# A change to a kernel

A Trainium2 kernel in raw Bass. Each change is traced through the code before it is run; then its result is given, and at the end why.

## The inputs

From the reference program:

~~~python
D_MODEL = 1024
BATCH = 1
SEQ = 1024
DEPTH = 1
CHUNK = 64
Q_BLOCK = 2 * CHUNK
D_MIX = D_MODEL
ATTN_HEADS = 8
HEAD_DIM = 64
D_ATTN = ATTN_HEADS * HEAD_DIM
D_CONV = D_MIX - D_ATTN
CONV_WIDTH = 3
N_EXPERTS = 32
TOP_K = 4
D_EXPERT = D_MODEL
SWIGLU_LIMIT = 7.0
SWIGLU_ALPHA = 1.702
MOE_BLOCK = 128
N_MOD = 6
EPS = 1e-6
SPLITS = (D_ATTN, 2 * D_ATTN, 3 * D_ATTN, 3 * D_ATTN + ATTN_HEADS,
          3 * D_ATTN + ATTN_HEADS + D_CONV, 3 * D_ATTN + ATTN_HEADS + 2 * D_CONV)
D_IN_PROJ = 3 * D_ATTN + ATTN_HEADS + 3 * D_CONV
kernel_name = "hybrid_fox_shortconv_moe_adaln"
_drawn_inputs = setup_inputs
def setup_inputs(seed: int = 0) -> dict:
    key = jax.random.key(seed)
    ks = jax.random.split(key, 20)
    L, D = DEPTH, D_MODEL
    nrm = jax.random.normal
    return {
        "x": nrm(ks[0], (BATCH, SEQ, D), jnp.float32),
        "c": nrm(ks[1], (BATCH, D), jnp.float32),
        "w_ada": nrm(ks[2], (L, D, N_MOD * D), jnp.float32) * (0.5 * D ** -0.5),
        "b_ada": nrm(ks[3], (L, N_MOD * D), jnp.float32) * 0.01,
        "norm1_w": 1.0 + 0.1 * nrm(ks[4], (L, D), jnp.float32),
        "w_in": nrm(ks[5], (L, D, D_IN_PROJ), jnp.float32) * D ** -0.5,
        "b_forget": 3.0 + 0.5 * nrm(ks[6], (L, ATTN_HEADS), jnp.float32),
        "q_norm_w": 1.0 + 0.1 * nrm(ks[7], (L, HEAD_DIM), jnp.float32),
        "k_norm_w": 1.0 + 0.1 * nrm(ks[8], (L, HEAD_DIM), jnp.float32),
        "conv_w": nrm(ks[9], (L, CONV_WIDTH, D_CONV), jnp.float32) * CONV_WIDTH ** -0.5,
        "attn_out_norm_w": 1.0 + 0.1 * nrm(ks[10], (L, D_ATTN), jnp.float32),
        "conv_out_norm_w": 1.0 + 0.1 * nrm(ks[11], (L, D_CONV), jnp.float32),
        "w_out": nrm(ks[12], (L, D_MIX, D), jnp.float32) * D_MIX ** -0.5,
        "norm2_w": 1.0 + 0.1 * nrm(ks[13], (L, D), jnp.float32),
        "w_router": nrm(ks[14], (L, D, N_EXPERTS), jnp.float32) * D ** -0.5,
        "b_router": nrm(ks[15], (L, N_EXPERTS), jnp.float32) * 0.01,
        "w_gate_up": nrm(ks[16], (L, N_EXPERTS, D, 2 * D_EXPERT), jnp.float32) * D ** -0.5,
        "b_gate_up": nrm(ks[17], (L, N_EXPERTS, 2 * D_EXPERT), jnp.float32) * 0.01,
        "w_down": nrm(ks[18], (L, N_EXPERTS, D_EXPERT, D), jnp.float32) * D_EXPERT ** -0.5,
        "b_down": nrm(ks[19], (L, N_EXPERTS, D), jnp.float32) * 0.01,
    }
def setup_inputs(seed=0):
    import zlib
    import numpy as np
    out = dict(_drawn_inputs(seed))
    spreads = {}
    factors = {'b_ada': 3.027,
     'q_norm_w': 3.563,
     'k_norm_w': 3.945,
     'b_router': 6.101,
     'b_gate_up': 29.273,
     'b_down': 35.677}
    for name, (base, spread) in spreads.items():
        noise = np.random.default_rng([zlib.crc32(name.encode()), seed]).standard_normal(out[name].shape)
        drawn = base * np.exp(spread * noise) if base else spread * noise
        out[name] = __import__('jax').numpy.asarray(drawn.astype(out[name].dtype))
    for name, factor in factors.items():
        out[name] = (out[name] * factor).astype(out[name].dtype)
    return out
~~~

## The kernel

This version passes the check below. Parts that the changes do not touch are left out, as marked.

~~~python
import math
from contextlib import ExitStack
import concourse.bass as bass
from concourse import mybir
ALU = mybir.AluOpType
ACT = mybir.ActivationFunctionType
AX_X = mybir.AxisListType.X
F32 = mybir.dt.float32
F32R = mybir.dt.float32r
BF16 = mybir.dt.bfloat16
I32 = mybir.dt.int32
U32 = mybir.dt.uint32
P = 128
EPS = 1e-6
NEG = -(2.0 ** 100)
class Chain:
    def __init__(self, eng, sem, start=0):
        self.eng, self.sem, self.start, self.n = eng, sem, start, 0
    def link(self, ins):
        ins.then_inc(self.sem, 1)
        self.n += 1
        self.eng.wait_ge(self.sem, self.start + self.n)
class Shared:
    def semaphores(self, nc):
        self.held = []
        def sem(name):
            self.held.append(nc.alloc_semaphore(name=name))
            return self.held[-1]
        self.idle = sem(f"idle{nc.next_id()}")
        return sem
    def settle(self, eng):
        eng.sem_inc(self.idle, 1)
# ... lines 33 to 35 left out
def shared(nc, ctx, a, out):
    s = Shared()
    s.T, s.D = a["x"].shape[1], a["x"].shape[2]
    s.NT, s.KT = s.T // P, s.D // P
    s.H, s.HD = a["b_forget"].shape[1], a["q_norm_w"].shape[1]
# ... lines 41 to 47 stand in the diff
        return stack.enter_context(nc.sbuf_tensor(name, shape, dt))
    s.sb = sb
    dram = lambda name, shape, dt: nc.dram_tensor(name, shape, dt).ap()
    s.q_d = dram("q_d", [2, s.DA, s.T], F32)
    s.k_d = dram("k_d", [2, s.DA, s.T], F32)
    s.v_d = dram("v_d", [s.T, s.H, 2, s.HD], F32)
    s.extq_d = dram("extq_d", [s.H, 4, s.T], F32)
    s.extk_d = dram("extk_d", [s.H, 4, s.T], F32)
    s.out = out[0, :, :]
    s.topw_d = dram("topw_d", [s.T * s.TOPK, 1], F32)
    s.xn_d = dram("xn_d", [s.T, s.D], F32)
    s.list_d = dram("list_d", [s.E * s.T, 3], I32)
    s.ident = sb("ident", [P, P], F32)
# ... lines 61 to 65 left out
    s.table = sb("table", [1, 2, s.E + 1], I32)
    s.gate2 = sb("gate2", [P, s.D], F32)
    s.mask = sb("mask", [P, P], F32R)
    s.ident_r = sb("ident_r", [P, P], F32R)
    s.psum = ctx.enter_context(nc.psum_tensor("psum", [P, 8, 512], F32))
    return s
def project_block(nc, s, a):
    T, D, NT, KT, CT, H, HD, HALF = s.T, s.D, s.NT, s.KT, s.CT, s.H, s.HD, s.HALF
    SW = 256
    PIECE = 2
    NP = KT // PIECE
    psum = s.psum
    DA, DC = s.DA, s.DC
# ... lines 79 to 103 left out
    with ExitStack() as ctx:
        def sb(name, shape, dt, stack=ctx):
            return stack.enter_context(nc.sbuf_tensor(name, shape, dt))
        sem = s.semaphores(nc)
        raw = [s.slab[:, :, i * SW:(i + 1) * SW] for i in range(2)]
        whi, wlo = ([sb("a_" + n, [P, KT, SW], F32R), held.rearrange("p a (k n) -> p (a k) n", n=SW)]
# ... lines 110 to 556 left out
def attention_block(nc, s, a):
    T, D, NT, KT, H, HD = s.T, s.D, s.NT, s.KT, s.H, s.HD
    psum = s.psum
    QB = 4
# ... lines 561 to 564 left out
    R = 4
    PW = 2048
    NPIECE = 4 * D // PW * KT
    TB, OB = 4, 7
# ... lines 569 to 576 left out
        for at, i in ((0, 6), (1, 7), (4, 8), (5, 9), (6, 10), (7, 11), (9, 12), (11, 13)):
# ... lines 578 to 595 left out
    with ExitStack() as ctx:
        def sb(name, shape, dt):
            return ctx.enter_context(nc.sbuf_tensor(name, shape, dt))
        sem = s.semaphores(nc)
# ... lines 600 to 622 left out
        with nc.Block() as block:
# ... lines 624 to 655 left out
                def fetch(r):
                    k, at = r % KT, 2 * D + r // KT * PW
                    pool.dma_start(wp[r % 2][:, :], a["w_ada"][0, k * P:(k + 1) * P, at:at + PW]).then_inc(wp_in[r % 2], 16)
# ... lines 659 to 739 left out
            def _(pe):
# ... lines 741 to 793 left out
                def fold_out(u):
# ... lines 795 to 797 left out
                    for j in range(QB):
                        mm = nc.tensor.matmul(psum[:, TB + r % 3, j * HD:(j + 1) * HD], outT[u % 2][:, j * P:(j + 1) * P],
# ... lines 800 to 814 left out
def mixer_block(nc, s, a):
    T, D, NT, KT, CT, E, K4 = s.T, s.D, s.NT, s.KT, s.CT, s.E, s.TOPK
    psum = s.psum
    SL = 512
    NS = D // SL
    PIECE = 2
    NP = KT // PIECE
    with ExitStack() as ctx:
        def sb(name, shape, dt):
            return ctx.enter_context(nc.sbuf_tensor(name, shape, dt))
        sem = s.semaphores(nc)
        wraw = s.slab
        whi = [sb(f"c_whi{i}", [P, KT, SL], F32R) for i in range(NS)]
        wlo = [sb(f"c_wlo{i}", [P, KT, SL], F32R) for i in range(NS)]
# ... lines 829 to 834 left out
        xt = [sb(f"c_xt{i}", [P, D], F32) for i in range(2)]
        an = [sb(f"c_an{i}", [P, s.DA], F32) for i in range(2)]
        athi, atlo = ([s.early[0][:, n, i * s.DA:(i + 1) * s.DA] for i in range(2)] for n in range(2))
# ... lines 838 to 850 left out
        tri, ones_bf = sb("c_tri", [P, P], BF16), sb("c_ones_bf", [P, P], BF16)
# ... lines 852 to 858 stand in the diff
        x_in = [sem(f"c_x_in{i}") for i in range(2)]
# ... lines 860 to 862 left out
        assq, an_ok, at_mm, athi_ok, at_ok = sem("c_assq"), sem("c_an_ok"), sem("c_at_mm"), sem("c_athi_ok"), sem("c_at_ok")
# ... lines 864 to 885 left out
        with nc.Block() as block:
            @block.sync
            def _(sp):
# ... lines 889 to 893 left out
                for j in range(1, NS):
                    sp.wait_ge(wlo_ok, NP * j)
                    sp.dma_start(wraw[:, :, :], a["w_out"][0].rearrange("(k p) n -> p k n", p=P)
                                 [:, :, j * SL:(j + 1) * SL]).then_inc(w_in, 16)
# ... lines 898 to 1003 left out
            def _(dve):
# ... lines 1005 to 1055 left out
                def choose(i, b):
# ... lines 1057 to 1071 left out
                    nc.vector.tensor_tensor(sel[b][:, :], hotpos[:, 0, :], hotpos[:, 1, :], ALU.add).then_inc(sel_ok, 1)
                    assert own.n == CHOOSE
                def place(i, b):
# ... lines 1075 to 1093 left out
                    dve.sem_inc(slot_ok, 1)
                    assert own.n == PLACE
                def step(t, b):
# ... lines 1097 to 1102 left out
                        place(t - 2, b)
                    if there(t):
# ... lines 1105 to 1110 stand in the diff
                own.link(nc.vector.tensor_reduce(topsum[:, 0:NT], s.topw_all[:, :, :], AX_X, ALU.add))
                own.link(nc.vector.reciprocal(topsum[:, NT:2 * NT], topsum[:, 0:NT]))
                own.link(nc.vector.tensor_tensor(s.topw_all[:, :, :], s.topw_all[:, :, :],
                                                 topsum[:, NT:2 * NT].rearrange("p (t a) -> p t a", a=1)
# ... lines 1115 to 1131 stand in the diff
                    for h in range(2):
                        mm = nc.tensor.matmul(psum[:, 2 * g + h, :], s.ones_all[:, :],
                                              s.modacc[:, at + h * 512:at + (h + 1) * 512], start=True, stop=True)
                    mm.then_inc(bc_mm, 1)
# ... lines 1136 to 1138 left out
                def turn_attention(i, b):
                    pe.wait_ge(an_ok, i + 1)
                    if past(i, 1):
                        pe.wait_ge(at_ok, 2 * i)
                    for t in range(CT):
                        mm = nc.tensor.transpose(psum[:, 4, t * P:(t + 1) * P], an[b][:, t * P:(t + 1) * P], s.ident[:, :])
                    mm.then_inc(at_mm, 1)
                def project(i, b, piece):
                    if piece == 0:
                        pe.wait_ge(at_ok, 2 * i + 2)
                        if past(i, 2):
                            pe.wait_ge(x1_ok, i - 1)
                    for j, kts in (((0, range(KT)), (1, range(CT))), ((1, range(CT, KT)),))[piece]:
                        for kt in kts:
                            k = kt % CT
                            hi = athi[b][:, k * P:(k + 1) * P] if kt < CT else cthi[b][:, k, :]
                            lo = atlo[b][:, k * P:(k + 1) * P] if kt < CT else ctlo[b][:, k, :]
                            for q, (m_, w_) in enumerate(((hi, whi), (hi, wlo), (lo, whi))):
                                mm = nc.tensor.matmul(psum[:, 2 * b + j, :], m_, w_[j][:, kt, :],
                                                      start=(kt == 0 and q == 0), stop=(kt == KT - 1 and q == 2))
                    if piece:
                        mm.then_inc(y_mm, 1)
                def turn_norm(i, b):
# ... lines 1162 to 1164 left out
                    for k in range(KT):
                        mm = nc.tensor.transpose(psum[:, 5 + k // 4, (k % 4) * P:(k % 4 + 1) * P],
                                                 xn2[b][:, k * P:(k + 1) * P], s.ident[:, :])
                    mm.then_inc(h2_mm, 1)
                def logits(i, b):
# ... lines 1170 to 1172 left out
                    for k in range(KT):
                        mm = nc.tensor.matmul(psum[:, 7, 0:E], h2T[b][:, k, :], wr[:, k, :],
                                              start=(k == 0), stop=(k == KT - 1))
                    mm.then_inc(lg_mm, 1)
# ... lines 1177 to 1199 left out
                                 stop=True).then_inc(cnt_mm, 1)
def expert_block(nc, s, a, out):
# ... lines 1202 to 1208 stand in the diff
    LIMIT, ALPHA = 7.0, 1.702
    CAP = LIMIT / (1.0 + math.exp(-ALPHA * LIMIT))
    HALVES = [(j, h) for j in range(GU) for h in range(2)] + [(GU + j, h) for h in range(2) for j in range(DN)]
    NH = len(HALVES)
    LEAD = 3
    assert GU == 4 and DN == 2 and NH % NRAW == 0 and NH % NW == 0 and F == D
    with ExitStack() as ctx:
        def sb(name, shape, dt):
            return ctx.enter_context(nc.sbuf_tensor(name, shape, dt))
        sem = s.semaphores(nc)
        ring = sb("d_raw", [P, (NRAW - 2) * KH, SL], F32)
        raw = [s.slab[:, 0:KH, :], s.slab[:, KH:KT, :]] + [ring[:, i * KH:(i + 1) * KH, :] for i in range(NRAW - 2)]
        braw = ring[:, 2 * KH:, :].rearrange("p k n -> p (k n)")[:, 0:2 * F + D]
# ... lines 1222 to 1248 stand in the diff
            "bup_ok", "bhi_ok", "bhl_ok", "pick_ok", "pick_free"))
        entry_in, xg_in, roww_in = ([sem(f"d_{n}{b}") for b in range(2)] for n in ("entry_in", "xg_in", "roww_in"))
        y_st = [sem(f"d_y_st{b}") for b in range(2)]
        roww_ok = sem("d_roww_ok")
# ... lines 1253 to 1258 stand in the diff
        def consumed(n, q):
            return sum(counted(m, r) for m in range(n + 1) for r in range(2) if (m, r) <= (n, q))
        PER_GROUP = consumed(NH - 1, 1)
        RAW_CRED, UP_CRED, Y_CRED, DN_CRED = 2 * NRAW, 4, 2 * DN, 2 * DN
        ST_CRED = 16
        W_CRED = PER_GROUP - consumed(NH - NW - 1, 1)
        def wait_for_slot(eng, g, n, q):
            was, at = (g, n - NW) if n >= NW else (g - 1, n - NW + NH)
            j = HALVES[at][0]
            if counted(at, q):
                eng.wait_ge(w_free, W_CRED + PER_GROUP * was + consumed(at, q))
            elif j < GU:
                eng.wait_ge(gu_mm, 2 * GU * was + 2 * (j + 1))
            else:
                eng.wait_ge(dn_mm, DN_CRED + 2 * DN * was + 2 * (j - GU + 1))
        def groups(eng, body, wants_two=True):
# ... lines 1275 to 1292 stand in the diff
            return eng.value_load(s.table[0:1, 0, E:E + 1], min_val=E, max_val=2 * E)
        def pair_count(g, i, b, sh):
            return 4 * g + 2 * i + (b + 1) * sh
        with nc.Block() as block:
            @block.sync
            def _(sp):
# ... lines 1299 to 1302 left out
                def load(e, g, n):
                    j, h = HALVES[n]
                    vacated(g, n)
                    if j < GU:
                        at = (j % 2) * F + (j // 2) * SL
                        src = gu[bass.ds(e, 1), h, :, :, at:at + SL]
                    else:
                        at = (j - GU) * SL
                        src = dn[bass.ds(e, 1), h, :, :, at:at + SL]
                    sp.dma_start(raw[n % NRAW], src.rearrange("e p k n -> (e p) k n")).then_inc(raw_in[n % NRAW], 16)
                for rows in (slice(0, E), slice(E, 2 * E)):
                    sp.dma_start(braw[rows, 0:2 * F], a["b_gate_up"][0]).then_inc(b_in, 16)
                    sp.dma_start(braw[rows, 2 * F:], a["b_down"][0]).then_inc(b_in, 16)
# ... lines 1316 to 1321 left out
                sp.sem_inc(wlo_ok, RAW_CRED)
                for i in range(2):
                    sp.sem_inc(raw_in[i], 16)
                sp.wait_ge(xg_in[0], 16)
# ... lines 1326 to 1328 left out
                groups(sp, body, wants_two=False)
                g = total(sp)
                for n in range(LEAD):
                    vacated(g, n)
                    sp.sem_inc(raw_in[n], 16)
            @block.gpsimd
            def _(pool):
                own = Chain(pool, pool_own)
                for b in range(2):
# ... lines 1338 to 1357 stand in the diff
                                            ).then_inc(roww_in[b], 16)
                def store(g):
                    pool.wait_ge(y_ok, Y_CRED + 2 * DN * g)
                    def scatter(b):
                        pool.indirect_dma_start(out=s.out,
                                                out_offset=bass.IndirectOffsetOnAxis(ap=dest[b][:, :], axis=0),
                                                in_=yst[b][:, :], in_offset=None, compute_op=ALU.add,
                                                bounds_check=T - 1, oob_is_err=False).then_inc(y_st[b], 16)
# ... lines 1366 to 1370 left out
                    with pool.Else():
                        pool.dma_start(spare[:, :], s.xn_d[0:P, 0:1]).then_inc(y_st[1], 16)
                def stored(g):
                    for b in range(2):
                        pool.wait_ge(y_st[b], ST_CRED + 16 * g)
# ... lines 1376 to 1380 left out
                def setup():
# ... lines 1382 to 1388 left out
                    pool.sem_inc(consts, 1)
                    for b in range(2):
                        pool.wait_ge(y_st[b], ST_CRED)
                setup()
                start = own.n
                LINKS = 7
# ... lines 1395 to 1401 stand in the diff
                        gather(b, g, b < blocks)
                    for b in range(2):
                        weigh(b)
                    for b in range(2):
                        own.link(nc.gpsimd.tensor_copy(dest_next[b][:, :], entry[b][:, 1:2]))
                        s.settle(pool)
                    store(g)
                    own.link(nc.gpsimd.memset(two[:, :], blocks - 1))
# ... lines 1410 to 1414 left out
                    pool.sem_inc(roww_ok, 1)
                    for b in range(2):
                        pool.wait_ge(xg_in[b], 16 * (g + 1))
                        pool.wait_ge(xt_mm[b], 2 * (g + 1))
# ... lines 1419 to 1422 left out
                pool.dma_start(xg[0][:, 0:1], s.xn_d[0:P, 0:1]).then_inc(xg_in[0], 16)
# ... lines 1424 to 1427 left out
                pool.wait_ge(xg_in[0], 16 * g + 16)
            @block.scalar
            def _(act):
                def split(g, n):
                    act.wait_ge(raw_in[n % NRAW], 32 * g + 16 * (n // NRAW) + 16)
                    for q in range(2):
                        part = slice(2 * q, 2 * q + 2)
# ... lines 1435 to 1475 stand in the diff
                split(0, 1)
# ... lines 1477 to 1495 stand in the diff
                        dve.wait_ge(whi_ok, 2 * NH * g + 2 * n + q + 1)
                        nc.vector.tensor_tensor(wlo[n % NW][:, part, :], raw[n % NRAW][:, part, :],
# ... lines 1498 to 1542 stand in the diff
                            for b in range(blocks):
                                clipped(g, n // 4 - 1, b, sh)
                            for b in range(blocks):
                                activated(g, n // 4 - 1, b, sh)
                        if n == 9:
# ... lines 1548 to 1554 stand in the diff
                        if n + LEAD < NH:
                            split(g, n + LEAD)
                        else:
                            split(g + 1, n + LEAD - NH)
                    for b in range(blocks):
                        output(g, 1, b, sh)
                dve.sem_inc(up_ok, UP_CRED)
                dve.wait_ge(b_in, 16 * 4)
                nc.vector.tensor_scalar(braw[0:2 * E, F:2 * F], braw[0:2 * E, F:2 * F], 1.0, None,
                                        ALU.add).then_inc(bup_ok, 1)
                split(0, 0)
                split(0, 1)
                dve.wait_ge(bhi_ok, 2)
# ... lines 1568 to 1574 stand in the diff
            def _(pe):
                pe.sem_inc(w_free, W_CRED)
                pe.sem_inc(dn_mm, DN_CRED)
                pe.sem_inc(pick_free, 1)
# ... lines 1579 to 1586 stand in the diff
                    pe.wait_ge(act_ok, pair_count(g, i, b, sh))
                    for t in range(4):
                        mm = nc.tensor.transpose(psum[:, 6 + b, t * P:(t + 1) * P], act_t[b][:, t * P:(t + 1) * P],
                                                 s.ident[:, :])
                    mm.then_inc(at_mm, sh)
                def vacated(g, j, b, sh):
                    if j == 0:
                        pe.wait_ge(up_ok, UP_CRED + 4 * g)
                    elif j in (1, 2):
                        pe.wait_ge(y_ok, 2 * DN * g + 2 * j)
# ... lines 1597 to 1602 left out
                def half(g, n, b, sh, blocks):
                    j, h = HALVES[n]
                    to = psum[:, 2 * (j % 3) + b, :]
                    if h == 0:
                        vacated(g, j, b, sh)
                    if j == 0:
                        pe.wait_ge(xt_ok[b], 2 * (g + 1))
                    if j >= GU:
# ... lines 1611 to 1635 stand in the diff
                def body(e, gs, g, blocks):
                    sh = 2 // blocks
                    if blocks == 2:
                        pe.wait_ge(xt_ok[0], 2 * (g + 1))
                        xt(1, g + 1)
                    else:
                        pe.sem_inc(xt_mm[1], 2)
                    for b in range(blocks):
                        half(g, 0, b, sh, blocks)
                        half(g, 1, b, sh, blocks)
                    for n in range(2, NH):
# ... lines 1647 to 1652 left out
                        if n == 10:
                            pe.wait_ge(at_ok, 4 * g + 4)
# ... lines 1655 to 1674 left out
            s.modacc = s.sb("modacc", [P, 4 * s.D], F32, mixer)
# ... lines 1676 to 1700 left out
~~~

## The check

Each version is built for the chip and then run in the instruction-level simulator with its race detector on. The run must end, and the outputs must be finite and agree with the reference within bounds. A version can fail by a data race, a semaphore race, a deadlock, NaN or inf, wrong values, a read of memory that it has not written, or a refusal by the build. The simulator fills memory that was never written with NaN and refuses most reads of bytes that still belong to an earlier tile.

## Change 1, to the kernel above

~~~diff
--- before.py
+++ after.py
@@ -41,7 +41,6 @@
     s.DA, s.DC = s.H * s.HD, a["conv_w"].shape[2]
     s.CT = s.DC // P
     s.E, s.TOPK = a["w_gate_up"].shape[1], 4
-    s.GB = 256
     s.HALF = 512
     assert s.T == s.D == 1024 and s.DA == s.DC == 512 and s.HD == 64 and s.E == 32
     def sb(name, shape, dt, stack=ctx):
@@ -852,7 +851,9 @@
         iota_e = sb("c_iota_e", [P, E], F32)
         entry = sb("c_entry", [P, NT, K4, 3], I32)
         slot = [sb(f"c_slot{i}", [P, K4], I32) for i in range(2)]
-        cnt = s.modacc[0:1, 2 * D:2 * D + 6 * E]
+        cnt = s.modacc[0:1, 2 * D:2 * D + 5 * E]
+        thr, more = (s.modacc[0:1, 2 * D + (5 + 8 * k) * E:2 * D + (13 + 8 * k) * E]
+                     .rearrange("p (g e) -> p g e", e=E) for k in range(2))
         crs = s.crs[:, :, :].rearrange("p a n -> p (a n)")
         cn_ok = sem("c_cn_ok")
         w_in, small_in, slab_in = sem("c_w_in"), sem("c_small_in"), sem("c_slab_in")
@@ -1105,6 +1106,10 @@
                         norm2(t, b)
                     if there(t - 1):
                         choose(t - 1, 1 - b)
+                nc.vector.memset(s.table[:, :, :], 0)
+                nc.vector.memset(cnt[:, 4 * E:5 * E], 1.0)
+                for g in range(T // P):
+                    nc.vector.memset(thr[:, g, :], float(g * P + P // 2) if g else -1.0)
                 steps(dve, step)
                 own = Chain(dve, dve_own)
                 dve.wait_ge(tope_ok, 1)
@@ -1115,17 +1120,16 @@
                                                  .broadcast_to([P, NT, K4]), ALU.mult))
                 dve.sem_inc(topw_ok, 1)
                 dve.wait_ge(cnt_mm, 1)
-                n, more, groups, ends, ones_e = (cnt[:, k * E:(k + 1) * E] for k in range(5))
+                n, groups, ends, two, ones_e = (cnt[:, k * E:(k + 1) * E] for k in range(5))
                 own.link(nc.vector.tensor_copy(n, psum[0:1, 0, 0:E]))
-                own.link(nc.vector.memset(groups, 1.0))
-                own.link(nc.vector.memset(ones_e, 1.0))
-                for g in range(1, T // s.GB):
-                    own.link(nc.vector.tensor_scalar(more, n, float(g * s.GB), None, ALU.is_gt))
-                    own.link(nc.vector.tensor_tensor(groups, groups, more, ALU.add))
+                own.link(nc.vector.tensor_tensor(
+                    more[:, :, :], thr[:, :, :], n.rearrange("p (a e) -> p a e", a=1).broadcast_to([1, T // P, E]),
+                    ALU.is_lt))
+                own.link(nc.vector.tensor_reduce(groups, more[:, :, :].rearrange("p g e -> p e g"), AX_X, ALU.add))
                 own.link(nc.vector.tensor_tensor_scan(ends, ones_e, groups, 0.0, ALU.mult, ALU.add))
-                own.link(nc.vector.memset(s.table[:, :, :], 0))
+                own.link(nc.vector.scalar_tensor_tensor(two, groups, float(P), n, ALU.mult, ALU.is_lt))
                 own.link(nc.vector.tensor_copy(s.table[:, 0, 1:E + 1], ends))
-                own.link(nc.vector.tensor_copy(s.table[:, 1, 0:E], n))
+                own.link(nc.vector.tensor_tensor(s.table[:, 1, 0:E], ends, two, ALU.subtract))
             @block.tensor
             def _(pe):
                 for g, at in enumerate((0, 3 * D, D, 2 * D)):
@@ -1202,7 +1206,8 @@
     T, D, KT, E = s.T, s.D, s.KT, s.E
     psum = s.psum
     F = a["w_down"].shape[2]
-    SL, GB = 512, s.GB
+    SL, HB = 512, P // 2
+    ROWS = (P, HB)
     GU, DN = 2 * F // SL, D // SL
     NRAW, NW = 6, 4
     KH = KT // 2
@@ -1222,27 +1227,27 @@
         whi = [sb(f"d_whi{i}", [P, KH, SL], F32R) for i in range(NW)]
         wlo = [sb(f"d_wlo{i}", [P, KH, SL], F32R) for i in range(NW)]
         xg = [sb(f"d_xg{b}", [P, D], F32) for b in range(2)]
-        entry = [sb(f"d_entry{b}", [P, 3], I32) for b in range(2)]
-        roww = [sb(f"d_roww{b}", [P, 1], F32) for b in range(2)]
-        rowt = [sb(f"d_rowt{b}", [P, 1], F32) for b in range(2)]
-        dest = [sb(f"d_dest{b}", [P, 1], I32) for b in range(2)]
-        dest_next = [sb(f"d_dest_next{b}", [P, 1], I32) for b in range(2)]
+        entry = [sb(f"d_entry{b}", [ROWS[b], 3], I32) for b in range(2)]
+        roww = [sb(f"d_roww{b}", [ROWS[b], 1], F32) for b in range(2)]
+        rowt = [sb(f"d_rowt{b}", [ROWS[b], 1], F32) for b in range(2)]
+        dest = [sb(f"d_dest{b}", [ROWS[b], 1], I32) for b in range(2)]
+        dest_next = [sb(f"d_dest_next{b}", [ROWS[b], 1], I32) for b in range(2)]
         two = sb("d_two", [1, 1], I32)
         spare = sb("d_spare", [P, 1], F32)
-        xthi = [sb(f"d_xthi{b}", [P, KT, P], F32R) for b in range(2)]
-        xtlo = [sb(f"d_xtlo{b}", [P, KT, P], F32R) for b in range(2)]
-        athi = [sb(f"d_athi{b}", [P, KT, P], F32R) for b in range(2)]
-        atlo = [sb(f"d_atlo{b}", [P, KT, P], F32R) for b in range(2)]
-        sg = [sb(f"d_sg{b}", [P, SL], F32) for b in range(2)]
-        glu = [sb(f"d_glu{b}", [P, SL], F32) for b in range(2)]
-        up = [sb(f"d_up{b}", [P, SL], F32) for b in range(2)]
+        xthi, xtlo, athi, atlo = (sb("d_" + n, [P, KT, P], F32R) for n in ("xthi", "xtlo", "athi", "atlo"))
+        xt2, at2 = (sb("d_" + n, [P, KT, P], F32R) for n in ("xt2", "at2"))
+        sg = [sb(f"d_sg{b}", [ROWS[b], SL], F32) for b in range(2)]
+        glu = [sb(f"d_glu{b}", [ROWS[b], SL], F32) for b in range(2)]
+        up = [sb(f"d_up{b}", [ROWS[b], SL], F32) for b in range(2)]
         act_t = [sb(f"d_act{b}", [P, SL], F32) for b in range(2)]
-        yst = [sb(f"d_yst{b}", [P, D], F32) for b in range(2)]
+        yst = [sb(f"d_yst{b}", [ROWS[b], D], F32) for b in range(2)]
+        gate_two, up_two, *y_two = (sb("d_" + n, [HB, SL], F32) for n in ("gate_two", "up_two", "y_two0", "y_two1"))
         bhl = sb("d_bhl", [P, 2 * F + D], F32R)
         rowe = sb("d_rowe", [P, P], F32)
         rowi = sb("d_rowi", [P, P], I32)
         colf, coli = sb("d_colf", [P, E], F32), sb("d_coli", [P, E], I32)
         pick = sb("d_pick", [P, P], F32R)
+        turned_x = psum[:, 6:8, :].rearrange("p a (k n) -> p (a k) n", n=P)
         raw_in = [sem(f"d_raw_in{i}") for i in range(NRAW)]
         b_in, consts, pool_own = sem("d_b_in"), sem("d_consts"), sem("d_pool_own")
         bup_ok, bhi_ok, bhl_ok, pick_ok, pick_free = (sem("d_" + n) for n in (
@@ -1253,6 +1258,8 @@
         whi_ok, wlo_ok, w_free = sem("d_whi_ok"), sem("d_wlo_ok"), sem("d_w_free")
         xt_mm, xthi_ok, xt_ok = ([sem(f"d_{n}{b}") for b in range(2)] for n in ("xt_mm", "xthi_ok", "xt_ok"))
         gu_mm, sg_ok, glu_ok, up_ok, act_ok = (sem("d_" + n) for n in ("gu_mm", "sg_ok", "glu_ok", "up_ok", "act_ok"))
+        gate_low, up_low, y_low = (sem("d_" + n) for n in ("gate_low", "up_low", "y_low"))
+        gate_sum, up_sum, y_sum = (sem("d_" + n) for n in ("gate_sum", "up_sum", "y_sum"))
         at_mm, athi_ok, at_ok, dn_mm, y_ok = (sem("d_" + n) for n in ("at_mm", "athi_ok", "at_ok", "dn_mm", "y_ok"))
         def counted(n, q):
             return not (HALVES[n][1] == 1 and q == 1)
@@ -1275,18 +1282,18 @@
             with eng.Fori(0, E) as e:
                 gs = eng.value_load(s.table[0:1, 0, bass.ds(e, 1)], min_val=0, max_val=2 * E)
                 ge = eng.value_load(s.table[0:1, 0, bass.ds(e + 1, 1)], min_val=1, max_val=2 * E)
-                n = eng.value_load(s.table[0:1, 1, bass.ds(e, 1)], min_val=0, max_val=T)
+                two_at = eng.value_load(s.table[0:1, 1, bass.ds(e, 1)], min_val=0, max_val=2 * E)
                 with eng.Fori(gs, ge) as g:
                     if not wants_two:
                         body(e, gs, g, 1)
                     else:
-                        with eng.If((g - gs) * GB + P < n):
+                        with eng.If(g + 1 > two_at):
                             body(e, gs, g, 2)
                         with eng.Else():
                             body(e, gs, g, 1)
         def slot_row(eng, e, gs, g, b):
             row = nc.s_assert_within(
-                e * T + (g - gs) * GB + b * P, 0, E * T - P,
+                e * T + (g - gs) * P + b * P, 0, E * T - P,
                 skip_runtime_bounds_check_because="an expert has at most T tokens: its groups end within T rows")
             return eng.snap(row)
         def total(eng):
@@ -1338,20 +1345,23 @@
                     own.link(nc.gpsimd.iota(dest_next[b][:, :], pattern=[[0, 1]], base=T, channel_multiplier=1))
                 own.link(nc.gpsimd.memset(yst[0][:, :], 0.0))
                 own.link(nc.gpsimd.memset(two[:, :], 0))
+                own.link(nc.gpsimd.memset(xg[1][HB:, :], 0.0))
+                own.link(nc.gpsimd.memset(act_t[1][HB:, :], 0.0))
                 for b in range(2):
-                    pool.dma_start(xg[b][:, 0:1], s.xn_d[0:P, 0:1]).then_inc(y_st[b], ST_CRED)
-                def fetch(b, e, gs, g):
-                    at = slot_row(pool, e, gs, g, b)
-                    pool.dma_start(entry[b][:, :], s.list_d[bass.ds(at, P), :]).then_inc(entry_in[b], 16)
+                    pool.dma_start(xg[b][0:ROWS[b], 0:1], s.xn_d[0:ROWS[b], 0:1]).then_inc(y_st[b], ST_CRED)
+                def fetch(b, e, gs, g, real):
+                    at = slot_row(pool, e, gs, g, b) if real else 0
+                    pool.dma_start(entry[b][:, :], s.list_d[bass.ds(at, ROWS[b]) if real else slice(0, ROWS[b]), :]
+                                   ).then_inc(entry_in[b], 16)
                 def gather(b, g, real):
                     pool.wait_ge(entry_in[b], 16 * (g + 1))
                     s.settle(pool)
                     if real:
-                        pool.indirect_dma_start(out=xg[b][:, :], out_offset=None, in_=s.xn_d[:, :],
+                        pool.indirect_dma_start(out=xg[b][0:ROWS[b], :], out_offset=None, in_=s.xn_d[:, :],
                                                 in_offset=bass.IndirectOffsetOnAxis(ap=entry[b][:, 0:1], axis=0)
                                                 ).then_inc(xg_in[b], 16)
                     else:
-                        pool.dma_start(xg[b][:, 0:1], s.xn_d[0:P, 0:1]).then_inc(xg_in[b], 16)
+                        pool.dma_start(xg[b][0:ROWS[b], 0:1], s.xn_d[0:ROWS[b], 0:1]).then_inc(xg_in[b], 16)
                 def weigh(b):
                     pool.indirect_dma_start(out=rowt[b][:, :], out_offset=None, in_=s.topw_d[:, :],
                                             in_offset=bass.IndirectOffsetOnAxis(ap=entry[b][:, 2:3], axis=0)
@@ -1395,7 +1405,7 @@
                 def body(e, gs, g, blocks):
                     own = Chain(pool, pool_own, start + LINKS * g)
                     for b in range(2):
-                        fetch(b, e, gs, g)
+                        fetch(b, e, gs, g, b < blocks)
                     stored(g)
                     aim(own)
                     for b in range(2):
@@ -1435,41 +1445,76 @@
                         wait_for_slot(act, g, n, q)
                         nc.scalar.activation(whi[n % NW][:, part, :], raw[n % NRAW][:, part, :],
                                              ACT.Copy).then_inc(whi_ok, 1)
-                def xt(b, count):
+                def xt(count):
                     for h in range(2):
-                        act.wait_ge(xt_mm[b], 2 * (count - 1) + h + 1)
-                        nc.scalar.activation(xthi[b][:, KH * h:KH * (h + 1), :].rearrange("p k n -> p (k n)"),
-                                             psum[:, 6 + h, :], ACT.Copy).then_inc(xthi_ok[b], 1)
+                        act.wait_ge(xt_mm[0], 2 * (count - 1) + h + 1)
+                        nc.scalar.activation(xthi[:, KH * h:KH * (h + 1), :].rearrange("p k n -> p (k n)"),
+                                             psum[:, 6 + h, :], ACT.Copy).then_inc(xthi_ok[0], 1)
+                def xt_two(count):
+                    act.wait_ge(xt_mm[1], 2 * count)
+                    nc.scalar.activation(xt2[:, :, 0:HB], turned_x[:, :, 0:HB], ACT.Copy).then_inc(xthi_ok[1], 2)
                 def sigmoid(g, i, b, sh):
-                    act.wait_ge(gu_mm, 2 * GU * g + 2 * (2 * i) + (b + 1) * sh)
-                    nc.scalar.activation(sg[b][:, :], psum[:, 2 * ((2 * i) % 3) + b, :], ACT.Sigmoid,
-                                         scale=ALPHA).then_inc(sg_ok, sh)
+                    if b == 0:
+                        act.wait_ge(gu_mm, 2 * GU * g + 2 * (2 * i) + (b + 1) * sh)
+                        gate = psum[:, 2 * ((2 * i) % 3), :]
+                    else:
+                        act.wait_ge(gate_sum, 2 * g + i + 1)
+                        gate = gate_two[:, :]
+                    nc.scalar.activation(sg[b][:, :], gate, ACT.Sigmoid, scale=ALPHA).then_inc(sg_ok, sh)
+                def low_rows(to, j):
+                    return nc.scalar.activation(to, psum[HB:P, 2 * (j % 3) + 1, :], ACT.Copy)
+                def gate_rows(g, i):
+                    act.wait_ge(gu_mm, 2 * GU * g + 2 * (2 * i) + 2)
+                    low_rows(gate_two[:, :], 2 * i).then_inc(gate_low, 1)
+                def up_rows(g, i):
+                    act.wait_ge(gu_mm, 2 * GU * g + 2 * (2 * i + 1) + 2)
+                    low_rows(up_two[:, :], 2 * i + 1).then_inc(up_low, 1)
+                def y_rows(g, jd):
+                    act.wait_ge(dn_mm, DN_CRED + 2 * DN * g + 2 * jd + 2)
+                    low_rows(y_two[jd][:, :], GU + jd).then_inc(y_low, 1)
                 def turned(g, i, b, sh):
                     act.wait_ge(at_mm, pair_count(g, i, b, sh))
-                    nc.scalar.activation(athi[b][:, 4 * i:4 * i + 4, :].rearrange("p k n -> p (k n)"),
-                                         psum[:, 6 + b, :], ACT.Copy).then_inc(athi_ok, sh)
+                    if b == 0:
+                        nc.scalar.activation(athi[:, 4 * i:4 * i + 4, :].rearrange("p k n -> p (k n)"),
+                                             psum[:, 6, :], ACT.Copy).then_inc(athi_ok, sh)
+                    else:
+                        nc.scalar.activation(at2[:, 4 * i:4 * i + 4, 0:HB],
+                                             turned_x[:, KH:KT, 0:HB], ACT.Copy).then_inc(athi_ok, sh)
                 def body(e, gs, g, blocks):
                     sh = 2 // blocks
                     if blocks == 2:
-                        xt(1, g + 1)
+                        xt_two(g + 1)
                     else:
                         act.sem_inc(xthi_ok[1], 2)
+                        for copied in (gate_low, up_low):
+                            act.sem_inc(copied, 2)
                     for n in range(NH):
                         if n == 6:
                             for b in range(blocks):
                                 turned(g, 0, b, sh)
                         if n in (2, 6):
-                            for b in range(blocks):
-                                sigmoid(g, n // 4, b, sh)
+                            sigmoid(g, n // 4, 0, sh)
+                            if blocks == 2:
+                                gate_rows(g, n // 4)
+                                sigmoid(g, n // 4, 1, sh)
+                        if n in (4, 8) and blocks == 2:
+                            up_rows(g, n // 4 - 1)
                         if n == 9:
                             for b in range(blocks):
                                 turned(g, 1, b, sh)
                         if n == 10:
-                            xt(0, g + 2)
+                            xt(g + 2)
+                        if n == 11:
+                            if blocks == 2:
+                                y_rows(g, 0)
+                            else:
+                                act.sem_inc(y_low, 2)
                         if n + LEAD < NH:
                             split(g, n + LEAD)
                         else:
                             split(g + 1, n + LEAD - NH)
+                    if blocks == 2:
+                        y_rows(g, 1)
                 nc.scalar.activation(sg[0][:, 0:1], s.eps[:, :], ACT.Sigmoid).then_inc(bhi_ok, 1)
                 act.sem_inc(y_ok, Y_CRED)
                 split(0, 0)
@@ -1477,19 +1522,28 @@
                 act.wait_ge(consts, 1)
                 act.wait_ge(bup_ok, 1)
                 nc.scalar.activation(bhl[:, :], braw[:, :], ACT.Copy).then_inc(bhi_ok, 1)
-                xt(0, 1)
+                xt(1)
                 split(0, 2)
                 groups(act, body)
             @block.vector
             def _(dve):
                 lower = slice(E, 2 * E)
-                def xt_low(b, count):
+                def xt_low(count):
                     for h in range(2):
-                        dve.wait_ge(xthi_ok[b], 2 * (count - 1) + h + 1)
-                        nc.vector.tensor_tensor(xtlo[b][:, KH * h:KH * (h + 1), :].rearrange("p k n -> p (k n)"),
+                        dve.wait_ge(xthi_ok[0], 2 * (count - 1) + h + 1)
+                        nc.vector.tensor_tensor(xtlo[:, KH * h:KH * (h + 1), :].rearrange("p k n -> p (k n)"),
                                                 psum[:, 6 + h, :],
-                                                xthi[b][:, KH * h:KH * (h + 1), :].rearrange("p k n -> p (k n)")
-                                                .bitcast(F32), ALU.subtract).then_inc(xt_ok[b], 1)
+                                                xthi[:, KH * h:KH * (h + 1), :].rearrange("p k n -> p (k n)")
+                                                .bitcast(F32), ALU.subtract).then_inc(xt_ok[0], 1)
+                def xt_two_low(count):
+                    dve.wait_ge(xthi_ok[1], 2 * count)
+                    nc.vector.tensor_tensor(xt2[:, :, HB:P], turned_x[:, :, 0:HB], xt2[:, :, 0:HB].bitcast(F32),
+                                            ALU.subtract).then_inc(xt_ok[1], 2)
+                def both_halves(rows, j):
+                    return nc.vector.tensor_tensor(rows, psum[0:HB, 2 * (j % 3) + 1, :], rows, ALU.add)
+                def gate_rows(g, i):
+                    dve.wait_ge(gate_low, 2 * g + i + 1)
+                    both_halves(gate_two[:, :], 2 * i).then_inc(gate_sum, 1)
                 def split(g, n):
                     for q in range(2):
                         part = slice(2 * q, 2 * q + 2)
@@ -1498,45 +1552,69 @@
                                                 whi[n % NW][:, part, :].bitcast(F32), ALU.subtract).then_inc(wlo_ok, 1)
                 def times_sigmoid(g, i, b, sh):
                     dve.wait_ge(sg_ok, pair_count(g, i, b, sh))
-                    nc.vector.scalar_tensor_tensor(glu[b][:, :], psum[:, 2 * ((2 * i) % 3) + b, :], LIMIT, sg[b][:, :],
+                    gate = psum[:, 2 * ((2 * i) % 3), :] if b == 0 else gate_two[:, :]
+                    nc.vector.scalar_tensor_tensor(glu[b][:, :], gate, LIMIT, sg[b][:, :],
                                                    ALU.min, ALU.mult).then_inc(glu_ok, sh)
                 def clipped(g, i, b, sh):
                     dve.wait_ge(gu_mm, 2 * GU * g + 2 * (2 * i + 1) + (b + 1) * sh)
-                    nc.vector.tensor_scalar(up[b][:, :], psum[:, 2 * ((2 * i + 1) % 3) + b, :], LIMIT + 1.0, 1.0 - LIMIT,
+                    if b == 0:
+                        value = psum[:, 2 * ((2 * i + 1) % 3), :]
+                    else:
+                        dve.wait_ge(up_low, 2 * g + i + 1)
+                        both_halves(up_two[:, :], 2 * i + 1).then_inc(up_sum, 1)
+                        dve.wait_ge(up_sum, 2 * g + i + 1)
+                        value = up_two[:, :]
+                    nc.vector.tensor_scalar(up[b][:, :], value, LIMIT + 1.0, 1.0 - LIMIT,
                                             ALU.min, ALU.max).then_inc(up_ok, sh)
                 def activated(g, i, b, sh):
                     dve.wait_ge(glu_ok, pair_count(g, i, b, sh))
                     dve.wait_ge(up_ok, UP_CRED + pair_count(g, i, b, sh))
-                    nc.vector.scalar_tensor_tensor(act_t[b][:, :], glu[b][:, :], CAP, up[b][:, :],
+                    nc.vector.scalar_tensor_tensor(act_t[b][0:ROWS[b], :], glu[b][:, :], CAP, up[b][:, :],
                                                    ALU.min, ALU.mult).then_inc(act_ok, sh)
                 def turned(g, i, b, sh):
                     dve.wait_ge(athi_ok, pair_count(g, i, b, sh))
-                    nc.vector.tensor_tensor(atlo[b][:, 4 * i:4 * i + 4, :].rearrange("p k n -> p (k n)"),
-                                            psum[:, 6 + b, :],
-                                            athi[b][:, 4 * i:4 * i + 4, :].rearrange("p k n -> p (k n)").bitcast(F32),
-                                            ALU.subtract).then_inc(at_ok, sh)
+                    if b == 0:
+                        nc.vector.tensor_tensor(atlo[:, 4 * i:4 * i + 4, :].rearrange("p k n -> p (k n)"),
+                                                psum[:, 6, :],
+                                                athi[:, 4 * i:4 * i + 4, :].rearrange("p k n -> p (k n)").bitcast(F32),
+                                                ALU.subtract).then_inc(at_ok, sh)
+                    else:
+                        nc.vector.tensor_tensor(at2[:, 4 * i:4 * i + 4, HB:P],
+                                                turned_x[:, KH:KT, 0:HB],
+                                                at2[:, 4 * i:4 * i + 4, 0:HB].bitcast(F32),
+                                                ALU.subtract).then_inc(at_ok, sh)
                 def output(g, jd, b, sh):
                     dve.wait_ge(dn_mm, DN_CRED + 2 * DN * g + 2 * jd + (b + 1) * sh)
                     dve.wait_ge(y_st[b], ST_CRED + 16 * (g + 1))
                     dve.wait_ge(roww_ok, g + 1)
                     cols = slice(jd * SL, (jd + 1) * SL)
-                    nc.vector.scalar_tensor_tensor(yst[b][:, cols], psum[:, 2 * ((GU + jd) % 3) + b, :],
-                                                   roww[b][:, 0:1], s.gate2[:, cols], ALU.mult,
-                                                   ALU.mult).then_inc(y_ok, sh)
+                    if b == 0:
+                        value = psum[:, 2 * ((GU + jd) % 3), :]
+                    else:
+                        dve.wait_ge(y_low, 2 * g + jd + 1)
+                        both_halves(y_two[jd][:, :], GU + jd).then_inc(y_sum, 1)
+                        dve.wait_ge(y_sum, 2 * g + jd + 1)
+                        value = y_two[jd][:, :]
+                    nc.vector.scalar_tensor_tensor(yst[b][:, cols], value, roww[b][:, 0:1],
+                                                   s.gate2[0:ROWS[b], cols], ALU.mult, ALU.mult).then_inc(y_ok, sh)
                 def body(e, gs, g, blocks):
                     sh = 2 // blocks
                     dve.wait_ge(pick_free, g + 1)
                     nc.vector.tensor_scalar(pick[:, :], rowe[:, :], colf[:, bass.ds(e, 1)], None,
                                             ALU.is_equal).then_inc(pick_ok, 1)
                     if blocks == 2:
-                        xt_low(1, g + 1)
+                        xt_two_low(g + 1)
                     else:
                         dve.sem_inc(xt_ok[1], 2)
+                        for done in (gate_sum, up_sum, y_sum):
+                            dve.sem_inc(done, 2)
                     for n in range(NH):
                         if n == 6:
                             for b in range(blocks):
                                 turned(g, 0, b, sh)
                         if n in (2, 6):
+                            if blocks == 2:
+                                gate_rows(g, n // 4)
                             for b in range(blocks):
                                 times_sigmoid(g, n // 4, b, sh)
                         if n in (4, 8):
@@ -1548,7 +1626,7 @@
                             for b in range(blocks):
                                 turned(g, 1, b, sh)
                         if n == 10:
-                            xt_low(0, g + 2)
+                            xt_low(g + 2)
                         if n == 11:
                             for b in range(blocks):
                                 output(g, 0, b, sh)
@@ -1568,7 +1646,7 @@
                 dve.wait_ge(consts, 1)
                 nc.vector.tensor_tensor(bhl[lower, :], braw[lower, :], bhl[lower, :].bitcast(F32),
                                         ALU.subtract).then_inc(bhl_ok, 1)
-                xt_low(0, 1)
+                xt_low(1)
                 split(0, 2)
                 groups(dve, body)
             @block.tensor
@@ -1579,8 +1657,7 @@
                 def xt(b, count):
                     pe.wait_ge(xg_in[b], 16 * count)
                     for k in range(KT):
-                        mm = nc.tensor.transpose(psum[:, 6 + k // KH, (k % KH) * P:(k % KH + 1) * P],
-                                                 xg[b][:, k * P:(k + 1) * P], s.ident[:, :])
+                        mm = nc.tensor.transpose(turned_x[:, k, :], xg[b][:, k * P:(k + 1) * P], s.ident[:, :])
                         if k % KH == KH - 1:
                             mm.then_inc(xt_mm[b], 1)
                 def turn(g, i, b, sh):
@@ -1611,25 +1688,30 @@
                         pe.wait_ge(at_ok, pair_count(g, h, b, sh))
                     def bias(last):
                         at = (j % 2) * F + (j // 2) * SL if j < GU else 2 * F + (j - GU) * SL
-                        mm = nc.tensor.matmul(to, pick[:, :], bhl[:, at:at + SL], start=False, stop=last)
+                        mm = nc.tensor.matmul(to[0:ROWS[b], :], pick[:, 0:ROWS[b]], bhl[:, at:at + SL], start=False, stop=last)
                         if j == GU + DN - 1 and b == blocks - 1:
                             mm.then_inc(pick_free, 1)
                         return mm
-                    if h == 1 and j > 0:
+                    closes = h == 1 and j == 0 and b == 0
+                    if h == 1 and not closes:
                         bias(False)
-                    hi, lo = (xthi, xtlo) if j < GU else (athi, atlo)
+                    if b == 0:
+                        hi, lo = (xthi, xtlo) if j < GU else (athi, atlo)
+                        products = ((hi, whi), (hi, wlo), (lo, whi))
+                    else:
+                        hilo = xt2 if j < GU else at2
+                        products = ((hilo, whi), (hilo, wlo))
                     for k in range(KH):
                         if b == 0 and k % 2 == 0:
                             pe.wait_ge(wlo_ok, RAW_CRED + 2 * NH * g + 2 * n + k // 2 + 1)
-                        for q, (m_, w_) in enumerate(((hi, whi), (hi, wlo), (lo, whi))):
-                            mm = nc.tensor.matmul(to, m_[b][:, KH * h + k, :], w_[n % NW][:, k, :],
+                        for q, (m_, w_) in enumerate(products):
+                            mm = nc.tensor.matmul(to, m_[:, KH * h + k, :], w_[n % NW][:, k, :],
                                                   start=(h == 0 and k == 0 and q == 0),
-                                                  stop=(h == 1 and k == KH - 1 and q == 2 and j > 0))
+                                                  stop=(h == 1 and k == KH - 1 and q == len(products) - 1 and not closes))
                         if b == blocks - 1 and k % 2 == 1 and counted(n, k // 2):
                             mm.then_inc(w_free, 1)
-                    if h == 1 and j == 0:
-                        if b == 0:
-                            pe.wait_ge(pick_ok, g + 1)
+                    if closes:
+                        pe.wait_ge(pick_ok, g + 1)
                         mm = bias(True)
                     if h == 1:
                         mm.then_inc(gu_mm if j < GU else dn_mm, sh)
~~~

### Trace

1. Hunks in order.
 - `s.GB` goes.
 - `cnt` shrinks to 5E; `thr` and `more` take `s.modacc[0:1]` columns 2D+5E..2D+13E and 2D+13E..2D+21E.
 - Memsets of `s.table`, `ones_e` and `thr` move before `steps`.
 - The group count is recomputed; table row 1 becomes `ends - two`.
 - Expert block: second block has 64 rows (`ROWS`); `xt2`/`at2` hold hi and lo side by side; four `*_two` tiles are new.
 - `turned_x` views banks 6 and 7; six semaphores are new (`gate_low`, `up_low`, `y_low` and the three sums).
 - Pool zeroes rows 64.. of `xg[1]` and `act_t[1]`; fetch and gather take 64 rows.
 - ACT copies the lower halves, DVE adds them; PE runs two products for b=1 and biases 64 rows.

2. Group arithmetic. `thr` is -1, 192, 320, ... 960, and `groups` counts `thr < n`. n=0 gives 1; n=192 gives 1 with two = (128<192) = 1; n=193 gives 2 and two = (256<193) = 0; n=1024 gives 8 and two 0. `If(g + 1 > two_at)` with ends=5, two=1 gives 5>4 for g=4 and 4>4 false for g=3; with two=0 it is never true. An extra group needs n>192 and then 128 each, so 4096 entries add at most 32, for a total of at most 64 = `2 * E`. Capacity and bounds agree.

3. Operands of the new count code. `n` broadcast to [1,8,32] matches `thr`. The reduction runs over g innermost into [1,32]. `scalar_tensor_tensor` gives (groups*128)<n. Each is linked, so each result is complete before its reader. Columns end at 2048+672=2720, inside 4D.

4. Do the early memsets collide with another reader of `modacc`? PE's broadcast reads `s.modacc[:, at + h * 512:...]` with at=2D last, which covers both `thr` and `ones_e`. Formerly DVE wrote there only after `dve.wait_ge(cnt_mm, 1)`. Now the order needs DVE to have passed `bc_mm` at 4 before `steps`. DVE's lines 1005 to 1055, where such a wait and the evacuation of banks 6 and 7 might stand, are left out. Other users of columns 2D+6E..2D+21E may also stand in unseen lines. This stays open. The memsets carry no link of their own; later DVE instructions in the same strict FIFO do carry linked waits before `thr` is read.

5. Slots. `fetch` with b=1 unreal now reads list rows 0:64, so `entry[1]` holds valid rows, and `dest_next[1]` may name real tokens. Would they be scattered? `two` is set to `blocks - 1` after `store(g)`, and the printed `Else` sends a spare DMA instead. A real b=1 starts 128 rows after its group: group 6 with two ends at 7*128+64=960, within T.

6. Unwritten bytes. PE transposes all 128 rows of `xg[1]` and `act_t[1]`. Rows 64.. are zeroed by linked Pool memsets before `xg_in[1]` is ever incremented and before `consts`, which DVE awaits before any `act_ok`. Rows 0..63 come from the gather and from `activated`. Chain `start = own.n` is read after the two new links and `LINKS` is per body, so that count holds.

7. The hi/lo product. Stationary `xt2[:, k, :]` has hi in columns 0..63 and lo in 64..127, so output rows 0..63 get hi*whi+hi*wlo and rows 64..127 get lo*whi+lo*wlo. The bias goes to `to[0:64]` only. Adding the halves gives x*w+bias once. start=True at k=0, q=0 covers all 128 rows, and the bias has start=False. For b=1, j=0 the bias is issued before the products; does it see `pick`? `half(g, 1, 0)` ran first and closes with `pe.wait_ge(pick_ok, g + 1)`.

8. Banks. Gate i=0, b=1 is bank 1. ACT reads psum[64:128] after `gu_mm` 8g+2; DVE reads psum[0:64] after `gate_low` 2g+1. The next writer of that bank is j=3, whose wait is in lines 1597 to 1602, unseen; any wait on `glu_ok` for b=1 covers both reads, since `times_sigmoid` follows `gate_sum`. For j=0 the wait `up_ok` covers `up_sum` and thus `up_low`; for j=1,2 `y_ok` covers `y_low`. Banks 6 and 7: ACT `xt_two` waits for `xt_mm[1]`, DVE for `xthi_ok[1]`, and PE's first half of b=1 waits for `xt_ok[1]` before any `turn`. `turned` for b=1 reads `KH:KT`, bank 7, which is 6+b.

9. Can ACT overwrite `gate_two` for i=1 while DVE reads i=0? At n=6 ACT first runs `turned(g, 0, 1)`, waiting for `at_mm` 4g+2, hence `act_ok`, hence `glu_ok`. `up_two` at n=8 lies behind the same wait. `y_two[0]` of group g+1 is copied only after that group's down matmuls, and PE waited at j=2 for `y_ok` 4(g+1)+4, which with the credit of 4 means all of group g.

10. Semaphore credits. A one-block group adds 2 to each new semaphore. `gate_low`/`up_low` increments of group g finished before `turned(g, 1, 1)` at n=9, so ACT's body-start increment cannot overtake them. `y_low` of y_rows(g,1) could still be in flight at body start, but its credit is placed at n=11, after `sigmoid(g+1, 1)` needed PE's j=2 and therefore `y_ok`. `y_sum` and `up_sum` are awaited by DVE itself.

11. Deadlock. At n=2 ACT issues `sigmoid` b=0, `gate_rows`, then awaits `gate_sum`; DVE does `gate_rows` first, needing only `gate_low`. At n=4 `up_rows` needs halves 2 and 3, with splits issued to 6. At n=11 `y_rows(g, 0)` needs halves 8 and 10, with splits far past them; DVE's `output` there waits on that same `y_low`. The final `y_rows(g, 1)` needs half 11, already split. No cycle.

12. Legality and space. ACT reads partitions 64.. and writes 0..; each DVE instruction has at most one PSUM tensor, and its SBUF inputs start at partition 0. Eight 4 KiB tiles become six, 32768 to 24576 bytes, and four 2 KiB tiles add 8192 (64-row tiles still reserve all partitions), so growth is zero. Six semaphores are added; the total in use cannot be formed.

13. Weighing. No printed line shows a fault. The riskiest new access is the early memset into `modacc` columns that PE broadcasts from; no printed line closes it, and a missing wait would be a data race. In the expert block, `turned` at n=6 closes the reuse of `gate_two`. PE refills banks 4 to 7 during the steps, so the broadcasts must be emptied early, which makes an earlier DVE wait plausible. The forecast is a pass, with that race as the main alternative.

Verdict before the run: it passes the check (chance of passing: 68 in 100).

### Result

The version passed the check.

## Why change 1 passed

A near version failed with a semaphore race:

~~~text
SemaphoreRace: Activation (I-7680) increments semaphore 140:d_y_low from 2 to 4 and is not ordered after DVE (I-8119)'s wait for it >= 1, which can be met by Activation (I-7664) (incremented it to 1) and also by this update: on hardware the wait may pass after either.
~~~

From that version to this one:

~~~diff
--- before.py
+++ after.py
@@ -1487,5 +1487,5 @@
                     else:
                         act.sem_inc(xthi_ok[1], 2)
-                        for copied in (gate_low, up_low, y_low):
+                        for copied in (gate_low, up_low):
                             act.sem_inc(copied, 2)
                     for n in range(NH):
@@ -1505,6 +1505,9 @@
                         if n == 10:
                             xt(g + 2)
-                        if n == 11 and blocks == 2:
-                            y_rows(g, 0)
+                        if n == 11:
+                            if blocks == 2:
+                                y_rows(g, 0)
+                            else:
+                                act.sem_inc(y_low, 2)
                         if n + LEAD < NH:
                             split(g, n + LEAD)
~~~

The easiest place to break is the credit to `y_low` in a one-block group. ACT raises it and DVE waits on it in `output`. ACT's `y_rows(g, 1)` is its last act in a two-block body, and nothing there makes ACT wait for DVE's `output`.

The near version added the 2 at body start through `for copied in (gate_low, up_low, y_low)`. The message fits that: ACT raises `d_y_low` from 2 to 4 while DVE's wait for >= 1, likely `output(0, 0, 1)` (2*0+0+1), is not ordered before it. The rule, from the message: an increment that could also meet a wait must be ordered after that wait, or after the increments that the wait counted.

Here `act.sem_inc(y_low, 2)` stands at `n == 11`. At n=6 ACT has passed `sigmoid`'s `gu_mm` wait for j=2. PE reached j=2 only after `pe.wait_ge(y_ok, 2 * DN * g + 2 * j)`, which is 8 for g=1. With `Y_CRED` 4, that takes all four of group 0's increments, the last of them issued by DVE after both of its `y_low` waits.

`gate_low` and `up_low` may stay at body start: `turned(g, 1, 1)` at n=9 waits on `at_mm`, which PE raises after `act_ok`, behind both DVE waits.

The trace in hindsight. The forecast was right. Step 10 decided it: it placed the `y_low` credit "at n=11, after `sigmoid(g+1, 1)`" and tied it to `y_ok`, the order that the near version lacked. Step 7 is loose: for b=1, j=0 the bias is issued before the products of h=1 only, after those of h=0, whose first carries start=True.

Step 10 spoke of increments in flight, an order that also suffices, where the message names DVE's wait, and left out `gate_sum`; ACT awaits that in `sigmoid` before `sg_ok`, which DVE awaits before its next body.

Step 13 ranked the `modacc` memset as riskiest. Step 4 left it open over left-out lines and step 13 could only call the missing wait plausible; step 8 for bank 1's reuse and step 5 partly for the scatter rested on left-out lines too. The run reports no race in any of them in the simulator; it settles nothing about the chip.

To carry over. When a skipped branch pays a semaphore's increments in one lump, check that the paying engine has already waited on something the waiting engine signals after its last wait on that semaphore, or that the payment is ordered after the increments those waits counted; here that meant paying late in the body, not at its start.
